# A change to a kernel

A Trainium2 kernel in raw Bass. Each change is traced through the code before it is run; then its result is given, and at the end why.

## The inputs

From the reference program:

~~~python
D_MODEL = 1024
BATCH = 1
SEQ = 512
DEPTH = 1
HEAD_DIM = 64
PLE_DIM = 256
RMS_EPS = 1e-6
DIL_HEADS = 8
DIL_PATTERNS = ((128, 1), (512, 4), (2048, 16))
DIL_BLOCK = 128
NSA_HEADS = 8
NSA_KV_HEADS = 2
CMP_BLOCK = 32
CMP_STRIDE = 16
CMP_HIDDEN = 256
SLC_BLOCK = 64
SLC_TOP_N = 16
SLC_FORCE = 1e9
WIN_SIZE = 512
WIN_BLOCK = 128
NSA_Q_CHUNK = 64
N_EXPERTS = 64
TOP_K = 8
N_GROUPS = 8
TOP_GROUPS = 4
EXPERT_HIDDEN = 256
SHARED_HIDDEN = 256
ROUTED_SCALE = 2.5
MOE_BLOCK = 256
A_WIDTH = DIL_HEADS * HEAD_DIM
B_WIDTH = NSA_HEADS * HEAD_DIM
KV_WIDTH = NSA_KV_HEADS * HEAD_DIM
IN_SIZES = (A_WIDTH, A_WIDTH, A_WIDTH, B_WIDTH, KV_WIDTH, KV_WIDTH, KV_WIDTH, KV_WIDTH, KV_WIDTH, KV_WIDTH, 3 * NSA_HEADS, D_MODEL, D_MODEL)
IN_COLS = sum(IN_SIZES)
kernel_name = "hybrid_dilated_nsa_moe_block"
~~~

The reference program's inputs, by name, type and shape:

~~~text
x: float32 [1, 512, 1024]
p: float32 [1, 1, 512, 256]
g_mix: float32 [1, 1024]
w_in: float32 [1, 1024, 4888]
cmp_pos_k: float32 [1, 32, 64]
cmp_w1_k: float32 [1, 2048, 256]
cmp_b1_k: float32 [1, 256]
cmp_w2_k: float32 [1, 256, 64]
cmp_pos_v: float32 [1, 32, 64]
cmp_w1_v: float32 [1, 2048, 256]
cmp_b1_v: float32 [1, 256]
cmp_w2_v: float32 [1, 256, 64]
w_branch_a: float32 [1, 512, 1024]
w_branch_b: float32 [1, 512, 1024]
w_out: float32 [1, 1024, 1024]
g_ffn: float32 [1, 1024]
w_router: float32 [1, 1024, 64]
router_bias: float32 [1, 64]
w_gate: float32 [1, 64, 1024, 256]
w_up: float32 [1, 64, 1024, 256]
w_down: float32 [1, 64, 256, 1024]
ws_gate: float32 [1, 1024, 256]
ws_up: float32 [1, 1024, 256]
ws_down: float32 [1, 256, 1024]
g_ple: float32 [1, 1024]
w_ple_gate: float32 [1, 1024, 1024]
w_ple: float32 [1, 256, 1024]
g_final: float32 [1024]
~~~

## The kernel

This version passes the check below. Parts that the changes do not touch are left out, as marked.

~~~python
from contextlib import ExitStack
import numpy as np
import concourse.bass as bass
from concourse import mybir
F32 = mybir.dt.float32
F32R = mybir.dt.float32r
I32 = mybir.dt.int32
BF16 = mybir.dt.bfloat16
ALU = mybir.AluOpType
ACT = mybir.ActivationFunctionType
AX_X = mybir.AxisListType.X
P = 128
S = 512
D = 1024
NT = S // P
KD = D // P
DH = 64
# ... lines 18 to 26 left out
COL_GB = COL_GA + D
# ... lines 28 to 43 left out
PASSES = ((0, 0), (0, 1), (1, 0))
# ... lines 45 to 51 left out
TWO_PARTS = ("q4", "q5", "q6", "q7")
# ... lines 53 to 56 left out
def layouts(inputs):
# ... lines 58 to 60 left out
    for name, c in PIECES:
        cols = list(range(c, c + DH)) + list(range(c + 4 * DH, c + 5 * DH)) if name in TWO_PARTS else slice(c, c + P)
        front.append(by_partitions(w_in[:, cols]))
    heads = wb.reshape(2, 4, DH, D).transpose(0, 2, 1, 3).reshape(P, 4, D)
    for m in range(KD):
        cols = slice(m * P, (m + 1) * P)
        front.append(np.concatenate([by_partitions(wa[:, cols]), heads[:, :, cols].reshape(P, -1)], axis=1))
# ... lines 68 to 121 left out
def build(nc, a, dbg=None):
# ... lines 123 to 125 left out
    xn2_d = nc.dram_tensor("xn2_rows", (S, D), F32, kind="Internal").ap()
    rows_d = nc.dram_tensor("expert_rows", (S * 8, D), F32, kind="Internal").ap()
    ctx = ExitStack()
    with ctx:
# ... lines 130 to 138 left out
        Y0 = H0 + NT * D
        G0 = Y0 + NT * D
# ... lines 141 to 149 left out
        h = sb("h", H0, [P, NT, D])
        y = sb("y", Y0, [P, NT, D])
# ... lines 152 to 160 left out
        bank = [ps(f"bank{i}", [P, 512]) for i in range(8)]
# ... lines 162 to 176 left out
        PIECE = {n: i for i, (n, _) in enumerate(pieces)}
# ... lines 178 to 182 left out
        for n, b_ in enumerate(buf_of):
# ... lines 184 to 186 left out
        for n, (name, _) in enumerate(pieces):
# ... lines 188 to 196 left out
        for n, (name, _) in enumerate(pieces):
# ... lines 198 to 221 left out
        def norm_sums(dve, t, src, junk, msum):
            return nc.vector.tensor_tensor_reduce(out=junk, in0=src, in1=src, scale=1.0 / D, scalar=EPS,
                                                  op0=ALU.mult, op1=ALU.add, accum_out=msum[:, t:t + 1])
# ... lines 225 to 244 left out
        F = {n: sem("f_" + n) for n in "done evicted scored biased exped scaled transposed copied values y_out".split()}
# ... lines 246 to 258 left out
        last_unit = {p_: max(i for i, u in enumerate(units) if u["pair"] == p_) for p_ in range(8)}
        first_unit = {p_: min(i for i, u in enumerate(units) if u["pair"] == p_) for p_ in range(8)}
# ... lines 261 to 274 left out
        for f, v in enumerate(products):
# ... lines 276 to 280 left out
        for f, v in enumerate(products):
# ... lines 282 to 369 left out
        def front_tensor(pe):
            def part(f, j):
# ... lines 372 to 375 left out
                if v[0] == "wide":
# ... lines 377 to 379 left out
                    for k in range(2 * j, 2 * j + 2):
                        for i, (zx, zw) in enumerate(PASSES):
                            last = nc.tensor.matmul(out[:, :], w6_hl[:, slot_at[n], zw, k, :], x_hl[:, zx, k, :],
                                                    start=k + i == 0, stop=k == KD - 1 and i == 2)
                elif v[0] == "rows":
# ... lines 385 to 388 left out
                    for k in range(4 * (j % 2), 4 * (j % 2) + 4):
                        for i, (zx, zw) in enumerate(PASSES):
                            last = nc.tensor.matmul(out[:, (t % 2) * 256:(t % 2) * 256 + 256], x_hl[:, zx, k, t * P:(t + 1) * P],
                                                    w6_hl[:, slot_at[n]:slot_at[n] + 2, zw, k, :], start=k + i == 0, stop=k == KD - 1 and i == 2)
                else:
                    if j == 0:
                        pe.wait_ge(s_hg, 2)
                    for k in range(2 * j, 2 * j + 2):
                        for i, (zx, zw) in enumerate(PASSES):
                            last = nc.tensor.matmul(out[0:24, :], gn_hl[:, zw, k, :], x_hl[:, zx, k, :], start=k + i == 0, stop=k == KD - 1 and i == 2)
                if j == 3:
                    last.then_inc(F["done"], 1)
            def scores(i):
# ... lines 402 to 407 left out
                for t in range(NT) if u["br"] == 0 else (u["qt"],):
                    for hh in range(2):
                        rows = slice(64 * hh, 64 * hh + 64)
# ... lines 411 to 446 left out
            for k, zx in [(0, 0), (1, 0), (0, 1), (1, 1)] + [(k, zx) for zx in range(2) for k in range(2, KD)]:
                pe.wait_ge((s_hi, s_lo)[zx], k + 1)
                if (k, zx) == (0, 0):
                    pe.wait_ge(s_split, 1)
                for zw in range(2 - zx):
                    last = nc.tensor.matmul(bank_of(0)[:, :], w6_hl[:, slot_at[0], zw, k, :], x_hl[:, zx, k, :],
                                            start=k + zx + zw == 0, stop=k == KD - 1 and zx == 1)
            last.then_inc(F["done"], 1)
            for f in range(1, N_FIRST):
                for j in range(4):
                    part(f, j)
# ... lines 458 to 486 left out
            for i in range(NU):
                if i + 2 < NU:
                    scores(i + 2)
                for v in in_slot[i]:
                    part(*v)
# ... lines 492 to 498 left out
        def front_vector(dve):
# ... lines 500 to 514 left out
            def compress_blocks(i):
# ... lines 516 to 518 left out
                for half in range(2):
                    for par in range(2):
                        for g in range(2):
                            src = slice(64 * g, 64 * g + 64)
# ... lines 523 to 569 left out
            def add_bias(i):
# ... lines 571 to 586 left out
                for hh in range(2):
                    nc.vector.tensor_tensor_reduce(out=sc[:, i % 3, hh, 0:n_of(u)], in0=bank[BS[hh]][:, 0:n_of(u)],
                                                   in1=bias[:, u["pair"] % 2, hh, S - n_of(u):S], scale=1.0, scalar=0.1 * BIG, op0=ALU.add, op1=ALU.min,
                                                   accum_out=minus_max[:, i % 4, hh:hh + 1]).then_inc(F["biased"], 1)
            def scale(i):
# ... lines 592 to 634 left out
            scale(0)
            for i in range(NU):
                if i + 2 < NU:
                    add_bias(i + 2)
                if i + 1 < NU:
                    scale(i + 1)
# ... lines 641 to 653 left out
        def front_scalar(act):
# ... lines 655 to 661 left out
            for k in range(KD):
                act.wait_ge(s_x_T[k // 2], 16)
                nc.scalar.activation(x_hl[:, 0, k, :], x_T[:, k, :], ACT.Copy, scale=g_col[:, k:k + 1]).then_inc(s_hi, 1)
# ... lines 665 to 669 left out
            for t in range(NT):
                act.wait_ge(s_rr, t + 1)
                last = nc.scalar.activation(diag[:, t, :], ident, ACT.Copy, scale=rr[:, t:t + 1])
# ... lines 673 to 679 left out
            nc.scalar.activation(gates, psv(BT[0], NT, 24), ACT.Sigmoid).then_inc(s_hg, 1)
# ... lines 681 to 686 left out
            def exps(i):
                u = units[i]
                if u["br"] == 0:
                    act.wait_ge(s_c, u["pair"] - 3)
                    for hh in range(2):
                        nc.scalar.activation(sc[:, i % 3, hh, 0:NT * NC], sc[:, i % 3, hh, 0:NT * NC], ACT.Exp, scale=-1.0).then_inc(F["exped"], 1)
                    return
                for hh in range(2):
                    act.wait_ge(F["biased"], 2 * i + hh + 1)
                    nc.scalar.activation(sc[:, i % 3, hh, 0:n_of(u)], sc[:, i % 3, hh, 0:n_of(u)], ACT.Exp, scale=-1.0,
                                         bias=minus_max[:, i % 4, hh:hh + 1], accum_out=rowsum[:, i % 4, hh:hh + 1]).then_inc(F["exped"], 1)
            def copies(i):
# ... lines 699 to 701 left out
                for hh in range(2):
                    act.wait_ge(F["transposed"], 2 * i + hh + 1)
                    rows, n = (slice(0, NC), S) if u["br"] == 0 else (slice(0, P), n_of(u))
# ... lines 705 to 741 left out
        trio = lambda a_, b_, c_: [[(v, row, 32, row) for row in (0, 32, 64)] + [(c_, 96, 32, 32 * i)] for i, v in enumerate((a_, b_))]
# ... lines 743 to 762 left out
        for s, u in enumerate(steps):
# ... lines 764 to 770 left out
        slot_of, landed_at, landed_gu, before, holder = {}, {}, {}, {}, {}
        for x, r in enumerate(load_order):
# ... lines 773 to 778 left out
        loads = sorted([(last_step[before[r]], 0, x, "gate_up") for x, r in enumerate(load_order) if r in before]
                       + [(last_step[before[r]] + 1, 1, x, "down") for x, r in enumerate(load_order) if r in before])
# ... lines 781 to 817 left out
        shT = [sb(f"shared_hT{t}", o, [P, 2, P]) for t, o in enumerate((G0 + 7168, place["mfull"][0], place["mfull"][0] + 256, N0))]
        wsd = [sb("w_shared_down0", K0 + (at_moe + 7) // 8 * 8, [P, D]), sb("w_shared_down1", place["dist"][0], [P, D])]
        assert at_moe + 8 + D <= WORK - 3072
# ... lines 821 to 829 left out
        raw = [sb(f"gate_up{b}", o, [P, 2, 2048])[:, :, :] for b, o in enumerate(gu_at)]
        Wd = [sb(f"down{b}", o, [P, 2, D])[:, :, :] for b, o in enumerate(down_at)]
        osb_t = sb("rows_out", G0 + 6144, [P, 2, D])
        osb = [osb_t[:, b, :] for b in range(2)]
        xgT = sb("xgT", K0 + WORK - 1024, [P, KD, CAP])[:, :, :]
        xg_t = sb("xg", X0 + 18432, [P, 2, D])
        xg = [xg_t[:, b, :] for b in range(2)]
        cn = ("gu_half sig merged_pe merged mt_hi mt_lo wo_done h_done ms rr xn stored xt_done xt_dve xt_act r_done listing_pe listing_act listing_dve listing_pool "
# ... lines 838 to 840 left out
        for engine, done in (("pe", "counts maskT_pe wnT_pe sorted sorted_too pos_pe before_pe offs_pe"), ("act", "sco maskT wnT part0 part1 part2"),
                             ("pool", "rest0 rest1"), ("dve", "mask wn cnt_sb perm perm32 smask order over_pe over")):
            for n, name in enumerate(done.split()):
# ... lines 844 to 857 left out
        def list_products(s, out):
            for r, row, n, _ in steps[s]:
                rows = slice(row, row + n)
# ... lines 861 to 876 left out
        def take_lists(dve, g, src):
            n, to = len(GROUPS[g]), slice(GROUPS[g][0], GROUPS[g][-1] + 1)
# ... lines 879 to 921 left out
        def middle_gpsimd(pool):
# ... lines 923 to 931 left out
            for c in range(2):
                pool.wait_ge(*LISTING["part%d" % c])
# ... lines 934 to 963 left out
        def middle_tensor(pe):
            pe.wait_ge(s_split, WM_PIECE + 1)
            for zx in range(2):
                for k in range(KD):
                    pe.wait_ge((s_yhi, s_ylo)[zx], k + 1)
                    for zw in range(2 - zx):
                        last = nc.tensor.matmul(bank[k // 4][:, :], w6_hl[:, SLOT_OF[0], zw, k, :], x_hl[:, zx, k, :],
                                                start=k % 4 + zx + zw == 0, stop=k % 4 == 3 and zx == 1)
            last.then_inc(M["merged_pe"], 1)
            for m in range(1, KD):
# ... lines 974 to 976 left out
                for i in range(2):
                    for k in range(4 * i, 4 * i + 4):
                        for j, (zx, zw) in enumerate(PASSES):
                            last = nc.tensor.matmul(bank[2 * (m % 4) + i][:, :], w6_hl[:, SLOT_OF[m], zw, k, :], x_hl[:, zx, k, :],
                                                    start=k % 4 + j == 0, stop=k % 4 == 3 and j == 2)
                last.then_inc(M["merged_pe"], 1)
            def out_proj(t, q, chunks_=range(KD)):
                lo = (2, 4, 0, 2)[q]
                for k in chunks_:
                    for i, (zx, zw) in enumerate(PASSES):
                        part_of_m = m_lo[:, k, t * P:(t + 1) * P] if zx else m_hi[:, t, k, :]
                        last = nc.tensor.matmul(bank[t][:, (q % 2) * 256:(q % 2 + 1) * 256], part_of_m,
                                                w6_hl[:, lo:lo + 2, zw, k, :], start=k + i == 0, stop=k == KD - 1 and i == 2)
# ... lines 990 to 1100 left out
        def middle_scalar(act):
# ... lines 1102 to 1104 left out
            def gate(m):
                nc.scalar.activation(gateT[:, m, :], gateT[:, m, :], ACT.Sigmoid)
                nc.scalar.activation(gateT[:, KD + m, :], gateT[:, KD + m, :], ACT.Sigmoid).then_inc(M["sig"], 1)
# ... lines 1108 to 1121 left out
            def turned_rows(t):
                act.wait_ge(M["xt_done"], t + 1)
                for k in range(4, KD):
                    last = nc.scalar.activation(xn2T[:, k, t * P:(t + 1) * P], psv(5, 4, P)[:, k - 4, :], ACT.Copy, scale=g2_col[:, k:k + 1])
# ... lines 1126 to 1132 left out
            for t in range(NT):
                if t == NT - 1:
                    act.wait_ge(M["r_done"], NT)
                last = nc.scalar.activation(sco[:, t, :], router_out(t), ACT.Sigmoid, scale=xpart[:, 4 + t:5 + t])
# ... lines 1137 to 1147 left out
            for t in range(NT):
                act.wait_ge(M["gu_done"], t + 1)
                nc.scalar.activation(shid[:, t, :], bank[t][:, 0:EH], ACT.Silu, scale=xpart[:, 4 + t:5 + t]).then_inc(M["silu"], 1)
            for t in range(2):
                shared_turned(act, t)
        def middle_vector(dve):
# ... lines 1154 to 1157 left out
            for m in range(KD):
                dve.wait_ge(M["sig"], m + 1)
# ... lines 1160 to 1295 left out
        def tables_before(dve, g):
            js = slice(16 * g, min(16 * g + 16, NOV))
# ... lines 1298 to 1323 left out
        emb = sb("emb", gu6[5], [P, NT, D])
        x3 = [sb(f"x3_{b}", o, [P, 2, KD, P], F32R) for b, o in enumerate((down6[5], gu6[0]))]
        sigt = [sb("sig_ple0", gu6[0] + 2048, [P, D]), sb("sig_ple1", place["mdil"][0], [P, D])]
        early = sb("ple_early", gu6[0], [P, 4, D])
# ... lines 1328 to 1330 left out
        junk = sb("squares", place["dist"][0], [P, D])[:, :]
        pTt = junk.rearrange("p (c n) -> p c n", c=2)
        wg_at = [gu6[2] + D * k for k in range(4)] + [down6[2] + D * k for k in range(2)] + [gu6[1] + D * k for k in range(2)]
        wg_in = [sb("w_gate_ple0", gu6[2], [P, 4, D]), sb("w_gate_ple4", down6[2], [P, 2, D]), sb("w_gate_ple6", gu6[1], [P, 2, D])]
        wg_raw = [wg_in[0][:, k, :] for k in range(4)] + [wg_in[1][:, k, :] for k in range(2)] + [wg_in[2][:, k, :] for k in range(2)]
        wg_lo = [sb(f"w_gate_lo{k}", o, [P, D], F32R)[:, :] for k, o in enumerate(wg_at)]
        hi_at = [gu6[3] + D * k for k in range(4)] + [down6[3] + D * k for k in range(2)] + [gu6[1] + D * (2 + k) for k in range(2)]
        wg_hi = [sb(f"w_gate_hi{k}", o, [P, D], F32R)[:, :] for k, o in enumerate(hi_at)]
        ring = [sb(f"rows{b}", o, [P, 4, D]) for b, o in enumerate((gu6[4], X0 + 16384, K0 + WORK - 4096, G0 + 4096))]
# ... lines 1340 to 1342 left out
        T = {n: sem("t_" + n) for n in "turned turned_sb w_hi w_lo mm emb took x_hi x_lo ss rr sig gated h3 ss2 rr2 out".split()}
# ... lines 1344 to 1347 left out
        part = small[:, 96:112]
        half_sums = small[:, 112:128]
        WG_ORDER = (6, 7, 0, 1, 2, 3, 4, 5)
        def rest_of_gate(n):
            k = WG_ORDER[n]
            nc.vector.wait_ge(T["w_hi"], n + 1)
            nc.vector.scalar_tensor_tensor(out=wg_lo[k], in0=wg_raw[k], scalar=gpk[:, k:k + 1], in1=wg_hi[k].bitcast(F32),
# ... lines 1355 to 1361 left out
        def gate_up_products(s):
            for k in range(KD):
                for r, row, n, _ in steps[s]:
                    rows = slice(row, row + n)
# ... lines 1366 to 1380 left out
        def step_down_products(s):
            for i in range(2):
                for c in range(2):
                    for r, row, n, _ in steps[s]:
                        rows = slice(row, row + n)
# ... lines 1386 to 1388 left out
        def experts_sync(sp):
# ... lines 1390 to 1439 left out
            x_of = {x: last_step[r] for x, r in enumerate(load_order)}
# ... lines 1441 to 1514 left out
        def experts_vector(dve):
# ... lines 1516 to 1524 left out
            for s in range(NS):
                if s == 1:
                    take_lists(dve, 1, bank[BL][:, 4 * LIST:8 * LIST])
                for n in [n for part in lists_in(s) for n in part]:
# ... lines 1529 to 1548 left out
        def experts_scalar(act):
# ... lines 1550 to 1552 left out
            def rows_out(s):
# ... lines 1554 to 1556 left out
                nc.scalar.activation(osb[s % 2][:, 512:1024], bank[BO[1]][:, :], ACT.Copy, scale=wts[:, s:s + 1]).then_inc(E["o_act"], 1)
            def round_gate(k):
                act.wait_ge(s_wg[2 if k >= 6 else k // 4], 16)
                nc.scalar.activation(wg_hi[k], wg_raw[k], ACT.Copy, scale=gpk[:, k:k + 1]).then_inc(T["w_hi"], 1)
# ... lines 1561 to 1614 left out
                    pool.indirect_dma_start(out=xg[0], out_offset=None, in_=xn2_d,
                                            in_offset=bass.IndirectOffsetOnAxis(ap=idx_v, axis=0),
                                            bounds_check=S - 1, oob_is_err=False).then_inc(V["xg"], 16)
                    pool.wait_ge(V["dve"], 6 * j + O_ACT)
                    pool.sem_inc(s_tick2, 1)
                    pool.indirect_dma_start(out=rows_d, out_offset=bass.IndirectOffsetOnAxis(ap=dst_v, axis=0),
                                            in_=osb[0], in_offset=None, bounds_check=8 * S - 1, oob_is_err=False).then_inc(V["stored"], 16)
                    pool.wait_ge(V["stored"], 16 * j + 16)
        def overflow_tensor(pe):
            pe.wait_ge(M["tables"], 2)
            more = pe.value_load(ntot[0:1, 0:1], min_val=0, max_val=NOV)
            with pe.If(more > 0):
                pe.wait_ge(E["o_dve"], NS)
                pe.wait_ge(E["o_act"], NS)
                pe.wait_ge(E["idx"], len(GROUPS))
                pe.wait_ge(T["turned_sb"], 2)
                with pe.Fori(0, more) as j:
                    r = pe.value_load(etab[0:1, bass.ds(j, 1)], min_val=0, max_val=NE - 1)
                    pe.wait_ge(V["dve"], 6 * j + OH)
                    for t in range(NT):
                        last = nc.tensor.matmul(bank[BL][:, 0:LIST], onehot[:, t, :], tokw[:, :, t, bass.ds(r, 1)], start=t == 0, stop=t == NT - 1)
                    last.then_inc(V["pe"], 1)
                    pe.wait_ge(V["xg"], 16 * j + 16)
                    gathered_transposes(0, xg[0], V)
                    gathered_transposes(1, xg[0], V)
                    pe.wait_ge(V["dve"], 6 * j + XT_IN)
                    pe.wait_ge(V["gate_up"], 16 * j + 16)
                    for k in range(KD):
                        last = nc.tensor.matmul(bank[BH][:, :], xgT[:, k, :], wgu[:, k, :, :], start=k == 0, stop=k == KD - 1)
                    last.then_inc(V["pe"], 1)
                    pe.wait_ge(V["dve"], 6 * j + HID)
                    hidden_transposes(V)
                    pe.wait_ge(V["dve"], 6 * j + HT_IN)
                    pe.wait_ge(V["down"], 16 * j + 16)
                    down_products(Wd[last6[4]], V)
                    pe.wait_ge(V["dve"], 6 * j + O_ACT)
        def overflow_vector(dve):
            dve.wait_ge(M["tables"], 2)
            more = dve.value_load(ntot[0:1, 0:1], min_val=0, max_val=NOV)
            with dve.If(more > 0):
                dve.wait_ge(E["list"], NS)
                for b in range(2):
                    dve.wait_ge(stored[b], 16 * ((NS + 1 - b) // 2))
                with dve.Fori(0, more) as j:
                    r = dve.value_load(etab[0:1, bass.ds(j, 1)], min_val=0, max_val=NE - 1)
                    nc.vector.tensor_scalar(slotq, C["slot"], q128[:, bass.ds(j, 1)], None, ALU.add)
                    dve.drain()
                    nc.vector.tensor_tensor(onehot, slotq.unsqueeze(1).to_broadcast([P, NT, CAP]),
                                            posm[:, r, :].unsqueeze(2).to_broadcast([P, NT, CAP]), ALU.is_equal).then_inc(V["dve"], 1)
                    dve.wait_ge(V["pe"], 6 * j + LISTED)
                    dve.sem_inc(s_tick5, 1)
                    nc.vector.tensor_copy(listed1, bank[BL][:, 0:LIST])
                    dve.drain()
                    nc.vector.scalar_tensor_tensor(out=place1[:, 0:1], in0=listed1[:, 0:1], scalar=float(S), in1=listed1[:, 1:2], op0=ALU.add, op1=ALU.add)
                    nc.vector.tensor_tensor(place1[:, 1:2], listed1[:, 3:4], listed1[:, 4:5], ALU.add)
                    dve.drain()
                    nc.vector.tensor_copy(idx_v, place1[:, 0:1]).then_inc(V["dve"], 1)
                    nc.vector.scalar_tensor_tensor(out=dst_v, in0=place1[:, 0:1], scalar=8.0, in1=listed1[:, 2:3], op0=ALU.mult, op1=ALU.add)
                    nc.vector.tensor_tensor(w_v, place1[:, 1:2], listed1[:, 5:6], ALU.add)
                    dve.wait_ge(V["pe"], 6 * j + XT_OUT)
                    for half in range(2):
                        last = nc.vector.tensor_copy(xgT[:, 4 * half:4 * half + 4, :], psv(BX[half], 4, P))
                    last.then_inc(V["dve"], 1)
                    dve.wait_ge(V["silu"], j + 1)
                    nc.vector.tensor_tensor(hid, hid, bank[BH][:, EH:2 * EH], ALU.mult).then_inc(V["dve"], 1)
                    dve.wait_ge(V["pe"], 6 * j + HT_OUT)
                    nc.vector.tensor_copy(hT, psv(BT2, 2, P)).then_inc(V["dve"], 1)
                    dve.wait_ge(V["pe"], 6 * j + DN)
                    for half in range(2):
                        last = nc.vector.tensor_scalar(osb[0][:, 512 * half:512 * half + 512], bank[BO[half]][:, :], w_v, None, ALU.mult)
                    last.then_inc(V["dve"], 1)
                    dve.wait_ge(V["stored"], 16 * j + 16)
        def overflow_scalar(act):
            act.wait_ge(M["tables"], 2)
            more = act.value_load(ntot[0:1, 0:1], min_val=0, max_val=NOV)
            with act.If(more > 0):
                act.wait_ge(E["hT_pe"], NS)
                with act.Fori(0, more) as j:
                    act.wait_ge(V["pe"], 6 * j + GU)
                    nc.scalar.activation(hid, bank[BH][:, 0:EH], ACT.Silu).then_inc(V["silu"], 1)
                    act.wait_ge(V["dve"], 6 * j + HID)
        BX3, BG = ((0, 7), (1, 2)), ((3, 4), (5, 6))
        BE = ((0, 7), (3, 4), (1, 2), (5, 6))
        def tail_sync(sp):
            for b in range(2):
                sp.wait_ge(stored[b], 16 * ((NS + 1 - b) // 2))
            sp.wait_ge(E["dn"], NS)
            for n in range(2 * NT):
                t, half = n // 2, n % 2
                mine = rows_d[t * 8 * P:(t + 1) * 8 * P, :].rearrange("(p j) n -> p j n", j=8)
                if t == 0:
                    for q in (2 * half, 2 * half + 1):
                        o = 2 * (q % 2)
                        if q == 0:
                            sp.dma_start(ring[0][:, 0, :], mine[:, 0, :]).then_inc(s_first, 16)
                            sp.dma_start(ring[0][:, 1, :], mine[:, 1, :]).then_inc(s_quarter[0], 16)
                        else:
                            sp.dma_start(ring[half][:, o:o + 2, :], mine[:, 2 * q:2 * q + 2, :]).then_inc(s_quarter[q], 16)
                else:
                    if n >= 4:
                        sp.wait_ge(T["took"], n - 3)
                    sp.dma_start(ring[n % 4][:, :, :], mine[:, 4 * half:4 * half + 4, :]).then_inc(s_rows[n % 4], 16)
            for t in range(NT - 1):
                sp.wait_ge(T["out"], t + 1)
                sp.dma_start(a["out"][0, t * P:(t + 1) * P, :], h[:, t, :]).then_inc(s_out, 16)
            for half in range(2):
                sp.wait_ge(T["out"], NT + half)
                cols = slice(512 * half, 512 * half + 512)
                sp.dma_start(a["out"][0, (NT - 1) * P:NT * P, cols], h[:, NT - 1, cols]).then_inc(s_out, 16)
            sp.wait_ge(s_out, 16 * (NT + 1))
        def tail_gpsimd(pool):
            def root(t, o, name):
                pool.wait_ge(T["ss" + name], 2 * t + 1)
                nc.gpsimd.tensor_scalar(part[:, o + t:o + t + 1], half_sums[:, o + 2 * t:o + 2 * t + 1], EPS, None, ALU.add)
                pool.drain()
# ... lines 1730 to 1735 stand in the diff
            for t in range(NT):
                root(t, 8, "2")
        def tail_tensor(pe):
            pe.wait_ge(T["turned_sb"], 2)
            pe.wait_ge(E["o_dve"], NS)
            pe.wait_ge(E["o_act"], NS)
            pe.wait_ge(s_p, 32)
            for t in range(NT):
                for i in range(2):
                    if t >= 2:
                        pe.wait_ge(s_quarter[2 * (t - 2) + i], 16)
                    for c in range(2):
                        last = nc.tensor.matmul(bank[BE[t][i]][:, :], pTt[:, c, t * P:(t + 1) * P], wpl[c][:, i * 512:(i + 1) * 512],
                                                start=c == 0, stop=c == 1)
                    last.then_inc(T["mm"], 1)
            def turn_tile(t):
                pe.wait_ge(T["took"], 2 * t + 2)
                if t < 2:
                    pe.wait_ge(T["emb"], 2 + 4 * t)
                for half in range(2):
                    for k in range(4):
                        c = (4 * half + k) * P
                        last = nc.tensor.transpose(bank[BX3[t % 2][half]][:, k * P:(k + 1) * P], h[:, t, c:c + P], ident)
                    last.then_inc(T["turned"], 1)
            def gate_part(t, i, js):
                if js[0] == 0 and t < 2:
                    pe.wait_ge(T["emb"], 4 + 4 * t)
                elif js[0] == 0:
                    pe.wait_ge(T["sig"], 2 * (t - 2) + i + 1)
                for k in js:
                    if i == 0 and k % 4 == 0:
                        pe.wait_ge(T["x_lo"], 2 * t + k // 4 + 1)
                    for n, (zx, zw) in enumerate(PASSES):
                        last = nc.tensor.matmul(bank[BG[t % 2][i]][:, :], x3[t % 2][:, zx, k, :], (wg_hi, wg_lo)[zw][k][:, i * 512:(i + 1) * 512],
# ... lines 1770 to 1783 stand in the diff
                    act.wait_ge(T["mm"], 2 * t + i + 1)
                    nc.scalar.copy(emb[:, t, i * 512:(i + 1) * 512], bank[BE[t][i]][:, :]).then_inc(T["emb"], 1)
            nc.scalar.activation(half_sums[:, 15:16], half_sums[:, 14:15], ACT.Sigmoid)
            def halves(t):
                if t >= 2:
                    act.wait_ge(T["mm"], 8 + 2 * (t - 1))
                for half in range(2):
                    act.wait_ge(T["turned"], 1 + 2 * t + half + 1)
                    nc.scalar.copy(x3[t % 2][:, 0, 4 * half:4 * half + 4, :], psv(BX3[t % 2][half], 4, P)).then_inc(T["x_hi"], 1)
            def squares(t, name, o, halves_of=(0, 1)):
                for half in halves_of:
                    if o:
                        act.wait_ge(T["h3"], 2 * t + half + 1)
                    act.drain()
                    nc.scalar.activation(junk[:, 0:512], h[:, t, 512 * half:512 * half + 512], ACT.Square, scale=D ** -0.5,
                                         accum_out=half_sums[:, o + 2 * t + half:o + 2 * t + half + 1]).then_inc(T[name], 1)
            def sigmoids(t, halves_of=(0, 1)):
                act.wait_ge(T["rr"], t + 1)
                for i in halves_of:
                    act.wait_ge(T["mm"], 8 + 2 * t + i + 1)
# ... lines 1804 to 1809 stand in the diff
            squares(1, "ss", 0)
            sigmoids(0)
            halves(2)
            squares(2, "ss", 0)
            sigmoids(1)
            halves(3)
            squares(3, "ss", 0)
            sigmoids(2)
            squares(0, "ss2", 8)
# ... lines 1819 to 1826 stand in the diff
                    dve.wait_ge(s_first, 16)
                    nc.vector.tensor_tensor(h[:, 0, :], h[:, 0, :], ring[0][:, 0, :], ALU.add)
                    dve.drain()
                    dve.wait_ge(s_quarter[0], 16)
                    nc.vector.tensor_tensor(h[:, 0, :], h[:, 0, :], ring[0][:, 1, :], ALU.add)
                    dve.drain()
                    for q in range(1, 4):
                        r = ring[q // 2][:, 2 * (q % 2):2 * (q % 2) + 2, :]
                        dve.wait_ge(s_quarter[q], 16)
                        nc.vector.tensor_tensor(r[:, 0, :], r[:, 0, :], r[:, 1, :], ALU.add)
                        dve.drain()
                        last = nc.vector.tensor_tensor(h[:, 0, :], h[:, 0, :], r[:, 0, :], ALU.add)
                        if q % 2:
                            last.then_inc(T["took"], 1)
                        dve.drain()
                    return
                for n in (2 * t, 2 * t + 1):
                    r = ring[n % 4]
                    dve.wait_ge(s_rows[n % 4], 16 if n < 6 else 32)
                    nc.vector.tensor_tensor(r[:, 0:2, :], r[:, 0:2, :], r[:, 2:4, :], ALU.add)
                    dve.drain()
                    nc.vector.tensor_tensor(r[:, 0, :], r[:, 0, :], r[:, 1, :], ALU.add)
                    dve.drain()
                    nc.vector.tensor_tensor(h[:, t, :], h[:, t, :], r[:, 0, :], ALU.add).then_inc(T["took"], 1)
                    dve.drain()
            def rests(t):
                for half in range(2):
                    dve.wait_ge(T["x_hi"], 2 * t + half + 1)
                    ks = slice(4 * half, 4 * half + 4)
                    nc.vector.tensor_tensor(x3[t % 2][:, 1, ks, :], psv(BX3[t % 2][half], 4, P), x3[t % 2][:, 0, ks, :].bitcast(F32), ALU.subtract).then_inc(T["x_lo"], 1)
            def gated(t, halves_of=(0, 1)):
                for i in halves_of:
                    cols = slice(i * 512, (i + 1) * 512)
                    dve.wait_ge(T["sig"], 2 * t + i + 1)
# ... lines 1861 to 1866 stand in the diff
                    nc.vector.scalar_tensor_tensor(out=h[:, t, cols], in0=h[:, t, cols], scalar=part[:, 12 + t:13 + t], in1=gfin[:, cols],
                                                   op0=ALU.mult, op1=ALU.mult).then_inc(T["out"], 1)
            for n in range(2, KD):
                rest_of_gate(n)
            dve.wait_ge(s_gp, 16)
            for t in range(NT):
                add_rows(t)
                rests(t)
            gated(0)
            gated(1)
            gated(2)
# ... lines 1878 to 1884 stand in the diff
            @block.sync
            def _(sp):
                front_sync(sp)
                middle_sync(sp)
                experts_sync(sp)
                overflow_sync(sp)
                tail_sync(sp)
            @block.gpsimd
            def _(pool):
                front_gpsimd(pool)
                middle_gpsimd(pool)
                experts_gpsimd(pool)
                overflow_gpsimd(pool)
                tail_gpsimd(pool)
            @block.tensor
            def _(pe):
                front_tensor(pe)
                middle_tensor(pe)
                experts_tensor(pe)
                overflow_tensor(pe)
                tail_tensor(pe)
            @block.vector
            def _(dve):
                front_vector(dve)
                middle_vector(dve)
                experts_vector(dve)
                overflow_vector(dve)
                tail_vector(dve)
            @block.scalar
            def _(act):
                front_scalar(act)
                middle_scalar(act)
                experts_scalar(act)
                overflow_scalar(act)
                tail_scalar(act)
def dump(nc, s, dst, src):
    with nc.Block() as block:
        @block.sync
        def _(sp):
            sp.dma_start(dst, src).then_inc(s, 16)
            sp.wait_ge(s, 16)
_INS = ["x", "p", "g_ffn", "w_router", "router_bias", "w_down", "ws_down", "g_ple", "w_ple_gate", "w_ple", "g_final"]
_LAID_OUT = ["x", "g_mix", "w_in", "cmp_pos_k", "cmp_w1_k", "cmp_b1_k", "cmp_w2_k", "cmp_pos_v", "cmp_w1_v", "cmp_b1_v", "cmp_w2_v", "w_branch_a", "w_branch_b", "w_out"]
def kernel(**inputs):
    import concourse.bacc as bacc
    from concourse.bass_utils import run_bass_kernel_spmd
    nc = bacc.Bacc("TRN2", target_bir_lowering=False, num_devices=1)
    arrays = {"in_" + n: np.ascontiguousarray(inputs[n]) for n in _INS}
    arrays["in_cst"] = constants()[0]
    arrays["in_g_ffn_col"] = np.ascontiguousarray(np.asarray(inputs["g_ffn"])[0].reshape(KD, P).T)
    arrays.update({"in_" + n: np.ascontiguousarray(v) for n, v in layouts(inputs).items()})
    arrays["in_ws_gate_up"] = np.stack([np.asarray(inputs[n])[0].reshape(KD, P, EH).transpose(1, 0, 2) for n in ("ws_gate", "ws_up")], axis=2).reshape(P, -1)
    arrays["in_w_gate_up"] = np.stack([np.asarray(inputs[n]).reshape(NE, P, KD, EH) for n in ("w_gate", "w_up")], axis=3).reshape(NE, P, -1)
    a = {n[3:]: nc.dram_tensor(n, v.shape, mybir.dt.from_np(v.dtype), kind="ExternalInput").ap() for n, v in arrays.items()}
    a["out"] = nc.dram_tensor("out_0", (1, S, D), F32, kind="ExternalOutput").ap()
    build(nc, a)
    r = run_bass_kernel_spmd(nc, [arrays], core_ids=[0])
    return r.results[0]["out_0"]
~~~

## The check

Each version is built for the chip and then run in the instruction-level simulator with its race detector on. The run must end, and the outputs must be finite and agree with the reference within bounds. A version can fail by a data race, a semaphore race, a deadlock, NaN or inf, wrong values, a read of memory that it has not written, or a refusal by the build. The simulator fills memory that was never written with NaN and refuses most reads of bytes that still belong to an earlier tile.

## Change 1, to the kernel above

~~~diff
--- before.py
+++ after.py
@@ -1730,6 +1730,10 @@
                 pool.wait_ge(T["ss" + name], 2 * t + 2)
                 nc.gpsimd.tensor_tensor(part[:, o + t:o + t + 1], part[:, o + t:o + t + 1], half_sums[:, o + 2 * t + 1:o + 2 * t + 2], ALU.add)
                 pool.drain()
+                if name and t == NT - 1:
+                    pool.wait_ge(T["ss2"], 2 * t + 3)
+                    nc.gpsimd.tensor_tensor(part[:, o + t:o + t + 1], part[:, o + t:o + t + 1], half_sums[:, 0:1], ALU.add)
+                    pool.drain()
                 nc.gpsimd.tensor_tensor(part[:, o + 4 + t:o + 5 + t], part[:, o + t:o + t + 1], C["nhalf"][:, 0:1], ALU.pow).then_inc(T["rr" + name], 1)
             for t in range(NT):
                 root(t, 0, "")
@@ -1770,14 +1774,25 @@
                                                 start=k + n == 0, stop=k == KD - 1 and n == 2)
                 if js[-1] == KD - 1:
                     last.then_inc(T["mm"], 1)
+            def last_quarter(q):
+                cols = slice(256 * q, 256 * q + 256)
+                if q == 0:
+                    pe.wait_ge(T["sig"], 2 * (NT - 3) + 2)
+                for k in range(KD):
+                    for n, (zx, zw) in enumerate(PASSES):
+                        last = nc.tensor.matmul(bank[BG[1][1]][:, cols], x3[1][:, zx, k, :], (wg_hi, wg_lo)[zw][k][:, 512 + 256 * q:768 + 256 * q],
+                                                start=k + n == 0, stop=k == KD - 1 and n == 2)
+                last.then_inc(T["mm"], 1)
             turn_tile(0)
             pe.wait_ge(T["w_lo"], KD)
-            for t in range(NT):
+            for t in range(NT - 1):
                 gate_part(t, 0, range(KD))
                 gate_part(t, 1, range(4))
-                if t + 1 < NT:
-                    turn_tile(t + 1)
+                turn_tile(t + 1)
                 gate_part(t, 1, range(4, KD))
+            gate_part(NT - 1, 0, range(KD))
+            for q in range(2):
+                last_quarter(q)
         def tail_scalar(act):
             for t in range(NT):
                 for i in range(2):
@@ -1804,6 +1819,16 @@
                     if t >= 2:
                         act.wait_ge(T["gated"], 2 * (t - 2) + i + 1)
                     nc.scalar.activation(sigt[t % 2][:, i * 512:(i + 1) * 512], bank[BG[t % 2][i]][:, :], ACT.Sigmoid, scale=part[:, 4 + t:5 + t]).then_inc(T["sig"], 1)
+            def last_sigmoid(q):
+                act.wait_ge(T["mm"], 8 + 2 * (NT - 1) + 2 + q)
+                act.wait_ge(T["gated"], 2 * (NT - 3) + 2)
+                nc.scalar.activation(sigt[1][:, 512 + 256 * q:768 + 256 * q], bank[BG[1][1]][:, 256 * q:256 * q + 256], ACT.Sigmoid,
+                                     scale=part[:, 3 + NT:4 + NT]).then_inc(T["sig"], 1)
+            def last_squares(q, o):
+                act.wait_ge(T["h3"], 2 * (NT - 1) + 2 + q)
+                act.drain()
+                nc.scalar.activation(junk[:, 0:256], h[:, NT - 1, 512 + 256 * q:768 + 256 * q], ACT.Square, scale=D ** -0.5,
+                                     accum_out=half_sums[:, o:o + 1]).then_inc(T["ss2"], 1)
             halves(0)
             squares(0, "ss", 0)
             halves(1)
@@ -1819,8 +1844,11 @@
             squares(1, "ss2", 8)
             sigmoids(3, (0,))
             squares(2, "ss2", 8)
-            sigmoids(3, (1,))
-            squares(3, "ss2", 8)
+            last_sigmoid(0)
+            squares(3, "ss2", 8, (0,))
+            last_sigmoid(1)
+            last_squares(0, 15)
+            last_squares(1, 0)
         def tail_vector(dve):
             def add_rows(t):
                 if t == 0:
@@ -1861,6 +1889,12 @@
                     nc.vector.tensor_tensor(emb[:, t, cols], emb[:, t, cols], sigt[t % 2][:, cols], ALU.mult).then_inc(T["gated"], 1)
                     dve.drain()
                     nc.vector.tensor_tensor(h[:, t, cols], h[:, t, cols], emb[:, t, cols], ALU.add).then_inc(T["h3"], 1)
+            def last_gated(q):
+                cols = slice(512 + 256 * q, 768 + 256 * q)
+                dve.wait_ge(T["sig"], 2 * (NT - 1) + 2 + q)
+                nc.vector.tensor_tensor(emb[:, NT - 1, cols], emb[:, NT - 1, cols], sigt[1][:, cols], ALU.mult).then_inc(T["gated"], 1)
+                dve.drain()
+                nc.vector.tensor_tensor(h[:, NT - 1, cols], h[:, NT - 1, cols], emb[:, NT - 1, cols], ALU.add).then_inc(T["h3"], 1)
             def finish(t):
                 dve.wait_ge(T["rr2"], t + 1)
                 for cols in (slice(0, D),) if t < NT - 1 else (slice(0, 512), slice(512, D)):
@@ -1878,7 +1912,8 @@
             finish(0)
             gated(3, (0,))
             finish(1)
-            gated(3, (1,))
+            last_gated(0)
+            last_gated(1)
             finish(2)
             finish(3)
         with nc.Block() as block:
~~~

### Trace

1. The hunks in order.
   - `root`: for name "2" and t = 3, a third wait `T["ss2"] >= 9` and an add of `half_sums[:, 0:1]` into `part[:, 11]`.
   - `tail_tensor`: new `last_quarter(q)` writes `bank[BG[1][1]]` columns 0:256, then 256:512. The loop now covers t = 0..2 in full, then `gate_part(3, 0, ...)`, then the two quarters.
   - `tail_scalar`: new `last_sigmoid(q)` reads that bank and writes `sigt[1]`. New `last_squares(q, o)` writes `junk[:, 0:256]` and `half_sums` column 15 or 0.
   - The scalar call order at the end changes to quarter sigmoids and squares.
   - `tail_vector`: new `last_gated(q)` on `emb`, `sigt[1]`, `h`. It replaces `gated(3, (1,))`.

2. Count of `T["mm"]`. The first loop of `tail_tensor` gives 4 × 2 = 8. Tiles 0, 1, 2 give two each: 10, 12, 14. `gate_part(3, 0, range(KD))` gives 15, `last_quarter(0)` 16, `last_quarter(1)` 17. The readers: `sigmoids(3, (0,))` waits for 8 + 6 + 0 + 1 = 15. `last_sigmoid(0)` waits for 8 + 6 + 2 + 0 = 16, and `last_sigmoid(1)` for 17. Each value matches its producer.

3. Count of `T["sig"]`. Tiles 0..2 give 6, `sigmoids(3, (0,))` 7, the quarters 8 and 9. `last_gated(q)` waits for 2·3 + 2 + q = 8 and 9. On the PE, `gate_part(3, 0)` waits for 2·1 + 0 + 1 = 3, which is the sigmoid of tile 1, half 0, the last reader of bank 5. `last_quarter(0)` waits for 2·1 + 2 = 4, the sigmoid of tile 1, half 1, the last reader of bank 6. So the bank is free when quarter 0 begins.

4. Count of `T["gated"]` and `T["h3"]`. Both reach 6 after tile 2, 7 after `gated(3, (0,))`, then 8 and 9. `last_sigmoid` waits `gated >= 4`, the reader of `sigt[1]` columns 512:1024 for tile 1, so the overwrite is ordered. `squares(3, "ss2", 8, (0,))` waits for 7. `last_squares(0, 15)` waits for 8 and `last_squares(1, 0)` for 9. All agree.

5. Count of `T["ss2"]` and the sums. Tiles 0..2 give 6. Half 0 of tile 3 gives 7 and writes column 8 + 6 = 14. Quarter 0 gives 8 and writes column 15, quarter 1 gives 9 and writes column 0. `root(3, 8, "2")` waits 7 and reads 8 + 6 = 14, waits 8 and reads 15, then waits 2·3 + 3 = 9 and reads 0. Three addends cover 512 + 256 + 256 columns, so the mean is complete.

6. Does reuse of column 0 race with its older use? `squares(0, "ss", 0)` wrote it and `root(0, 0, "")` read it before raising `T["rr"]`. ScalarE waits `T["rr"] >= 1` in `sigmoids(0)`, long before `last_squares(1, 0)`, and the pool drained between. Column 15 held the dummy sigmoid's output and the same engine issues `act.drain()` before rewriting it. `junk[:, 0:256]` has a drain ahead of each write as well. Closed by those lines.

7. Scale operand of `last_sigmoid`: `part[:, 3 + NT:4 + NT]` is column 7, equal to `4 + t` for t = 3. `sigmoids(3, (0,))` has already waited `rr >= 4` on this queue.

8. Deadlock question. ScalarE order is `sigmoids(3,(0,))`, `squares(2)`, `last_sigmoid(0)`, `squares(3,(0,))`, `last_sigmoid(1)`, and the two last squares. DVE runs `gated(3,(0,))` (sig 7), `finish(1)` (rr2 2, from ss2 4), `last_gated(0)` (sig 8), `last_gated(1)` (sig 9), `finish(2)`, `finish(3)`. No DVE step needs a later scalar step that needs that DVE step. The PE waits only for sig 3 and 4. No cycle.

9. DVE hazards: in `last_gated` a drain separates the `emb` write from its read. The `h` write of quarter 0 and the `emb` write of quarter 1 are disjoint from each other. `finish(3)` waits `rr2 >= 4`, which follows ss2 = 9 and therefore h3 = 9. Covered.

10. Accumulation bits in bank 6. `last_quarter(0)` starts with `start=k + n == 0`, which clears the bank's bits, and finishes its whole group of 24 matmuls. Then quarter 1 starts and clears them again. The Trainium skill's PSUM page says that `first_mm` clears bits, not data, so columns 0:256 keep their values. The two groups are sequential, not open together. No wrong sum comes from this.

11. Bank sharing across engines. `BG = ((3, 4), (5, 6))`, so `BG[1][1]` is bank 6 for both quarters, on all 128 partitions. The PE's last matmul of quarter 0 raises mm to 16. `last_sigmoid(0)` then passes `act.wait_ge(T["mm"], 16)` and reads `bank[BG[1][1]][:, 0:256]`. What holds quarter 1 on the PE? In `last_quarter` the only wait is under `if q == 0:`. For q = 1 there is none, so the PE proceeds straight to 24 matmuls into `bank 6[:, 256:512]`. `last_sigmoid(0)` raises sig to 8, and nothing on the PE waits for 8. ScalarE does not wait for 17 before that read either.

12. Are disjoint columns enough? The PSUM page says that TensorE writing and ScalarE reading the same bank and 32-partition quadrant at once raise `PSUM_COLLISION`, with disjoint columns included. The sharing must be ordered by bank, not by address. Here both operations touch four common quadrants of bank 6. Before the change the half-sigmoid read bank 6 only after both column halves were written, with no later PE write there. The overlap is therefore new.

13. Could timing separate them? `last_sigmoid(0)` follows `squares(2, "ss2", 8)`, which may delay it, but that is no order in either direction. Twenty-four further matmuls of 256 columns follow at once, and the read is released exactly when they begin. A detector that works from ordering sees an unordered pair.

14. Weighing: the counts, sums, scratch reuse and sizes all close. The one fault is the unordered PE write of `last_quarter(1)` against the ScalarE read of `last_sigmoid(0)` in bank 6. It lacks an ordering edge on every schedule. The forecast is a data race by PSUM bank conflict.

Verdict before the run: it fails with a data race (chance of passing: 8 in 100).

### Result

The version failed with a data race.

~~~text
PsumBankConflict: PSUM bank conflict (core 0): Activation READ(bank6) and the earlier PE WRITE(bank6) both use PSUM bank 6, partitions 0-31, and nothing orders them: the earlier instruction is PE instruction #5606 and engine Activation is only synchronized with PE instructions through #5586.
Prior Instruction I-9356 :  PE Matmult out=[dt.float32@bank6_set+256:[[512, 128], [1, 256]]] in=[dt.float32r@sb_w_gate_lo6_103_set+768:[[1024, 128], [1, 256]], dt.float32r@sb_x3_1_89_set+768:[[2048, 128], [1, 128]]] start_tensor_calc=False stop_tensor_calc=False tile_size=(128, 128) tile_position=(0, 0) 
Current Instruction I-12343 : ACT Activation wait:S[t_gated]>=4 out=[dt.float32@sb_sig_ple1_91_set+512:[[1024, 128], [1, 256]]] in=[dt.float32@bank6_set:[[512, 128], [1, 256]], 0, dt.float32@sb_small_55_set+103:[[640, 128], [1, 1]], 0] func=ActivationFunctionType.Sigmoid  update:S[t_sig]++1
~~~

## Trying a fix

Step 11 found it: PE #5606, which writes bank 6 from column 256, is the 20th matmul of `last_quarter(1)`, and Activation is synchronized only through #5586, where quarter 0 ends. Quarter 1 needs another bank; a PE wait on `T["sig"]` would serialise the quarters.

~~~diff
--- before.py
+++ after.py
@@ -1781,5 +1781,5 @@
                 for k in range(KD):
                     for n, (zx, zw) in enumerate(PASSES):
-                        last = nc.tensor.matmul(bank[BG[1][1]][:, cols], x3[1][:, zx, k, :], (wg_hi, wg_lo)[zw][k][:, 512 + 256 * q:768 + 256 * q],
+                        last = nc.tensor.matmul(bank[(BG[1][1], BX3[0][1])[q]][:, cols], x3[1][:, zx, k, :], (wg_hi, wg_lo)[zw][k][:, 512 + 256 * q:768 + 256 * q],
                                                 start=k + n == 0, stop=k == KD - 1 and n == 2)
                 last.then_inc(T["mm"], 1)
@@ -1823,5 +1823,5 @@
                 act.wait_ge(T["mm"], 8 + 2 * (NT - 1) + 2 + q)
                 act.wait_ge(T["gated"], 2 * (NT - 3) + 2)
-                nc.scalar.activation(sigt[1][:, 512 + 256 * q:768 + 256 * q], bank[BG[1][1]][:, 256 * q:256 * q + 256], ACT.Sigmoid,
+                nc.scalar.activation(sigt[1][:, 512 + 256 * q:768 + 256 * q], bank[(BG[1][1], BX3[0][1])[q]][:, 256 * q:256 * q + 256], ACT.Sigmoid,
                                      scale=part[:, 3 + NT:4 + NT]).then_inc(T["sig"], 1)
             def last_squares(q, o):
~~~

Quarter 1 moves to bank 7, so the read of bank 6 meets no later PE write. Bank 7 last held the turned tile 2; `rests(2)` reads it after `halves(2)`, and `gate_part(3, 0)` already waits for `x_lo` 8, past both readers. `last_sigmoid(1)` still waits for `mm` 17. No count or space changes. What remains is a second fault hidden behind the first, perhaps in the reused `half_sums` columns, whose orders however appear closed. Chance of passing: 90 in 100.

The patched version passed the check.

The pass confirms the cause: with quarter 1 in bank 7, no detector objection and no second fault appeared; the patched version was not run on a chip. The patch cures the fault without an added wait, so quarter 0's sigmoid may still overlap quarter 1's matmuls, and it gives up no part of the change. The write and the read had to move together. A PE wait for `T["sig"]` 8 before quarter 1, or a wait for `mm` 17 before quarter 0's read, would also order the pair, but either would take away that overlap.

## Why change 1 failed

The rule is that of the Trainium skill's PSUM page: two engines' accesses to one bank and quadrant must be ordered, even at disjoint columns. Before the change, the half's sigmoid waited for the whole half, and the PE wrote that bank no more. A run on a chip would be harmed whenever the accesses overlap: the page measured `PSUM_COLLISION` and wrong read data for this pairing. This kernel on a chip: not run.

The trace in hindsight. The forecast was right. Steps 11 and 12 decided it: no wait before quarter 1, and sharing judged by bank, not column.

Step 8 is false in "The PE waits only for sig 3 and 4". In `gate_part` it also waits for sig 1 and 2 for tile 2, and for `T["x_lo"]` 7 and 8 for tile 3, and `turn_tile` waits for `T["took"]`. No cycle follows from these, since `rests(3)` precedes `gated(0)` and `halves(3)` precedes `sigmoids(2)`, the first scalar step to wait for `T["gated"]`.

Step 13 is too strong in "released exactly when they begin": `T["mm"]` 16 is one condition of the read, which also stands behind `squares(2, "ss2", 8)` and a wait for `T["gated"]`. Its conclusion, that time gives no order, holds.

The passing run supports the counts of steps 2 to 5, which the patched version leaves unchanged.

To carry over. When a PSUM output is split into column pieces so that another engine can read one early, check that no access by a different engine, TensorE's writes above all, to the same bank and quadrant is unordered with that read; disjoint columns do not separate them.
